# A change to a kernel

A Trainium2 kernel in raw Bass. Each change is traced through the code before it is run; then its result is given, and at the end why.

## The inputs

From the reference program:

~~~python
D_MODEL = 1024
BATCH = 1
SEQ = 512
DEPTH = 2
N_MEM = 256
BLOCK_Q = 128
MIX_WIDTH = D_MODEL
MEM_WIDTH = D_MODEL // 4
MAIN_WIDTH = MIX_WIDTH - MEM_WIDTH
MEM_HEADS = 4
MEM_DIM = MEM_WIDTH // MEM_HEADS
MLA_V = 64
MLA_HEADS = MAIN_WIDTH // MLA_V
MLA_NOPE = 64
MLA_ROPE = 32
MLA_QK = MLA_NOPE + MLA_ROPE
Q_LORA = 384
KV_LORA = 256
ROPE_THETA = 10000.0
MAX_POS_OFFSET = 4096
FOX_DIM = 64
FOX_HEADS = MAIN_WIDTH // FOX_DIM
EPS = 1e-6
N_A = (DEPTH + 1) // 2
N_B = DEPTH // 2
A_IN = Q_LORA + KV_LORA + MLA_ROPE + MEM_WIDTH + MIX_WIDTH
B_IN = 3 * MAIN_WIDTH + FOX_HEADS + MEM_WIDTH + MIX_WIDTH
CHUNK = 64
HGRN_BLOCK = 16
SB_BLOCK = 128
N_EVEN = (DEPTH + 1) // 2
N_ODD = DEPTH // 2
A_HEADS = 4
A_DK = 128
A_DV = 128
A_QK = A_HEADS * A_DK
A_V = A_HEADS * A_DV
B_HEADS = 4
B_HD = 128
B_WIDTH = B_HEADS * B_HD
P_EVEN = 2 * A_QK + 2 * A_V + 3 * B_WIDTH
MIX_EVEN = A_V + B_WIDTH
C_HEADS = 8
C_DQK = 64
C_DV = 128
C_QK = C_HEADS * C_DQK
C_V = C_HEADS * C_DV
def setup_inputs(seed=0):
    out = dict(first_inputs(seed))
    for name, value in second_inputs(seed + 1).items():
        if name != "x":
            out[name + "_2"] = value
    return out
def setup_inputs(seed=0):
    import zlib
    import numpy as np
    out = dict(_drawn_inputs(seed))
    spreads = {}
    factors = {'norm_pre': 2.839,
     'norm_post': 4.898,
     'mem_norm': 8.0,
     'q_norm_a': 6.825,
     'kv_norm_a': 4.431,
     'ada_b_2': 2.892,
     'norm_mix_g_2': 8.0,
     'norm_ffn_g_2': 8.0,
     'hgrn_norm_g_2': 8.0,
     'odd_conv_b_2': 64.0,
     'odd_norm_g_2': 64.0,
     'ffn_conv_b_2': 21.402,
     'final_g_2': 8.195,
     'odd_conv_w_2': 5.505}
    for name, (base, spread) in spreads.items():
        noise = np.random.default_rng([zlib.crc32(name.encode()), seed]).standard_normal(out[name].shape)
        drawn = base * np.exp(spread * noise) if base else spread * noise
        out[name] = jnp.asarray(drawn.astype(out[name].dtype))
    for name, factor in factors.items():
        out[name] = (out[name] * factor).astype(out[name].dtype)
    return out
~~~

## The kernel

This version passes the check below. Parts that the changes do not touch are left out, as marked.

~~~python
from contextlib import ExitStack
import numpy as np
import concourse.bass as bass
from concourse import mybir
P = 128
S = 512
NB = S // P
D = 1024
KT = D // P
M = 256
DEPTH = 2
EPS = 1e-6
HEADS = 12
MEM_HEADS = 4
Q_LORA, KV_LORA, ROPE, NOPE = 384, 256, 32, 64
MLA_SCALE = float(NOPE + ROPE) ** -0.5
HD = 64
# ... lines 18 to 23 left out
RING = 3
SPLIT = 2
CHUNK = 256
ROT = 6
# ... lines 28 to 32 left out
AX_X = mybir.AxisListType.X
# ... lines 34 to 38 left out
WIDE = [S - P * j for j in range(NB)]
OFF = [0, 512, 896, 1152]
PACK = sum(WIDE)
TRI_BANK = [(0, 0), (1, 0), (2, 0), (2, 256)]
VEC_ROWS = {}
# ... lines 44 to 55 left out
SPLIT_AT, _at = {}, 0
# ... lines 57 to 59 left out
    SPLIT_AT[_n] = _at
    _at += _k
C_ID, C_ONE, C_NINCL, C_NONE, C_CAUSAL, C_ROT, C_FREQ = 0, 128, 256, 384, 512, 640, 672
# ... lines 63 to 83 left out
    before = np.where(t <= s, -1e30, 0.0).astype(np.float32)
    return np.concatenate([c, m.reshape(P, -1), before], axis=1)
def weight_plan(a):
# ... lines 87 to 91 left out
    def add(chunks, per=0):
# ... lines 93 to 104 left out
    kv = a["w_kv_up_a"][0].rearrange("(t p) (h n) -> p t h n", p=P, n=NOPE + HD)
    add([("kv_up", kv[:, :, :, 0:NOPE], 2, MAIN), ("kv_up", kv[:, :, :, NOPE:NOPE + HD], 2, MAIN)])
    add(k8("out_a", a["w_out"][0], 0, D), 3)
    w = a["w_in_b"][0]
    add(k8("in_b.f", w, 3 * MAIN, 3 * MAIN + P) + k8("in_b.v", w, 2 * MAIN, 3 * MAIN)
        + k8("in_b.qm", w, 2316, 2572) + k8("in_b.gate", w, 2572, 3596) + k8("in_b.q", w, 0, MAIN)
        + k8("in_b.k", w, MAIN, 2 * MAIN), 15)
# ... lines 112 to 123 left out
            half = (hi - lo) // 2
            for c in range(0, D, CHUNK):
                add([(f"ffn{l}.out", v[:, t:t + half, c:c + CHUNK], half, CHUNK) for t in (lo, lo + half)],
                    int(l == 0 and lo == 0))
    ffn(0)
    assert not ada
    w = a["odd_w_in_2"][0]
    add(k8("odd.gates", w, 3008, 3088) + k8("odd.qk", w, 0, 1024) + k8("odd.v", w, 1024, 2048)
        + k8("odd.og", w, 2048, 3072))
# ... lines 133 to 138 stand in the diff
    def wait_ge(self, sem, value):
        if self.seen.get(sem.name, 0) < value:
            self.eng.wait_ge(sem, value)
            self.seen[sem.name] = value
class Chain:
    def __init__(self, eng, sem):
        self.eng, self.sem, self.n = eng, sem, 0
    def step(self, ins):
        ins.then_inc(self.sem, 1)
        self.n += 1
    def settle(self):
        self.eng.wait_ge(self.sem, self.n)
    def link(self, ins):
        self.step(ins)
        self.settle()
def two_block_kernel(nc, a, out):
    plan = weight_plan(a)
    landing = []
    for n, (_, src, kt, _) in enumerate(plan):
        landing.append((landing[n - RING] if n >= RING else 0) + 16 * (kt if len(src.shape) == 4 else 1))
    with ExitStack() as ctx:
# ... lines 160 to 163 left out
        banks = [ctx.enter_context(nc.psum_tensor(f"bank{n}", [P, S], F32)) for n in range(8)]
# ... lines 165 to 169 left out
        identb = sb("identb", [P, P], BF16)
        causal = sb("causal", [P, P], BF16)
# ... lines 172 to 180 left out
        mx = sb("mx", [P, 2, NB])
        nmx = sb("nmx", [P, 2, NB])
        rsum = sb("rsum", [P, 2, NB])
# ... lines 184 to 194 left out
        ident = consts[:, C_ID:C_ID + P]
# ... lines 196 to 202 left out
        km = at("km", 112, DEPTH, 2, M)
# ... lines 204 to 215 left out
        qf, kf = at("qf", 0, HEADS, S), at("kf", 24, HEADS, S)
        v1 = at("v1", 48, NB, MAIN)
        gate = at("gate", 60, KT, S)
        qm = at("qm", 76, 2, S)
        probs = at("probs", 80, 2, PACK)
        probsT = at("probsT", 90, 2, 4, S)
# ... lines 222 to 269 left out
        emptied = {"act": sem("emptied_by_act"), "dve": sem("emptied_by_dve"),
# ... lines 271 to 273 left out
        wh_ready, wl_ready, w_part = sem("weights_high_part"), sem("weights_low_part"), sem("chunk_part_used")
        xh_ready, xl_ready, scaled = sem("high_part"), sem("low_part"), sem("normed")
        x_ready, x_added = sem("x_tile_ready"), sem("x_added_by_dve")
        ada_done, ada_summed = sem("ada_partial"), sem("ada_summed")
        cs_ready, mod_ready, const_ready = sem("silu_c_ready"), sem("mod_ready"), sem("bf16_constants")
        nmx_ready, rinv_ready, probs_ready = sem("neg_max_ready"), sem("inverse_sum_ready"), sem("probs_ready")
# ... lines 280 to 283 left out
        frows_set = sem("unit_rows_set")
# ... lines 285 to 296 left out
        post_scaled, mem_normed, cq_normed = sem("post_scaled"), sem("mem_normed"), sem("cq_normed")
        conv_ready, gelu_ready = sem("conv_ready"), sem("gelu_ready")
        stored, out_normed = sem("stored"), sem("out_normed")
        tiles, index, chunks, rotation = [], {}, [], []
        released, tile_chunk, mark = [], [], {}
        def wait_emptied(eng, key):
            _, owner, nth, _ = tiles[index[key]]
            eng.wait_ge(emptied[owner], nth + 1)
        def load_vectors(eng, queue):
            for name, (tile, row, k) in list(VEC_ROWS.items())[queue::2]:
                base, _, l = name.partition("/")
                src = a[base][int(l)] if l else a[base]
                if len(src.shape) > 1:
                    dims = " ".join("abc"[:len(src.shape)])
                    src = src.rearrange(f"{dims} -> ({dims})")
                eng.dma_start(vec_tok[row:row + k, tile, :], src.rearrange("(r p) -> r p", p=P)).then_inc(
# ... lines 313 to 315 left out
        def _(eng):
# ... lines 317 to 319 left out
            def bank(key, owner):
                if len(rotation) >= ROT:
                    _, who, nth, _ = tiles[rotation[-ROT]]
                    pe.wait_ge(emptied[who], nth + 1)
                rotation.append(len(tiles))
                return opened(key, owner, banks[(len(rotation) - 1) % ROT])
            def side(key, owner, last):
                if last is None:
                    pe.wait_ge(ssq_taken, counts["hn"])
                else:
                    wait_emptied(pe, last)
                return opened(key, owner, ssq_bank)
# ... lines 332 to 337 left out
            def done(ins):
                ins.then_inc(filled, 1)
            def chunk(stage):
# ... lines 341 to 349 left out
                pe.wait_ge(wl_ready, m + 1)
# ... lines 351 to 353 left out
            def ada_sums(lag):
                while counts["sum"] < counts["ada"] - lag:
# ... lines 356 to 359 left out
                    for half in range(2):
                        mm = eng.matmul(mod_bank[:, 2 * j + half:2 * j + half + 1],
                                        acc[:, j % ACC, half * P:(half + 1) * P], ones[:, 0:1], start=True, stop=True)
                    mm.then_inc(ada_summed, 1)
                    counts["sum"] += 1
            def three(o, ws, cols, xs, k, toks, first, last, swap=False):
                for i, (a_, b_) in enumerate(((0, 0), (0, 1), (1, 0))):
                    w, xx = ws[a_][:, k, cols], xs[b_][:, k, toks]
                    l_, r_ = (xx, w) if swap else (w, xx)
                    mm = eng.matmul(o, l_, r_, start=(first and i == 0), stop=(last and i == 2))
                return mm
            def features(key, owner, ws, cols, xs, kts, ready, n=S):
                b = bank(key, owner)
                for k in range(kts):
                    pe.wait_ge(xl_ready, SPLIT_AT[ready] + k + 1)
                    mm = three(b[0:cols.stop - cols.start, 0:n], ws, cols, xs, k, slice(0, n), k == 0, k == kts - 1)
                done(mm)
            def tokens(key, owner, ws, cols, xs, kts, blk, ready):
                b = bank(key, owner)
                pe.wait_ge(xl_ready, SPLIT_AT[ready] + kts)
                for k in range(kts):
                    mm = three(b[:, 0:cols.stop - cols.start], ws, cols, xs, k, slice(blk * P, (blk + 1) * P),
# ... lines 382 to 401 left out
            def wide(keys, owner, ws, xs, kts, ready, n=S):
                bs = [bank(key, owner) for key in keys]
                for k in range(kts):
                    pe.wait_ge(xl_ready, SPLIT_AT[ready] + k + 1)
                    for t, b in enumerate(bs):
                        mm = three(b[:, 0:n], ws, slice(t * P, (t + 1) * P), xs, k, slice(0, n), k == 0, k == kts - 1)
# ... lines 408 to 442 left out
            for n in range(VEC_TILES):
                rows = max(r + k for t, r, k in VEC_ROWS.values() if t == n)
# ... lines 445 to 480 left out
            b = bank(("krot",), "dve")
            wait_emptied(pe, ("kr",))
            done(eng.matmul(b[ropes, :], rot, kr[ropes, :], start=True, stop=True))
            project("in_a.gate", 4, "act", "x_a", xa, lag=1)
            h = 0
            for _ in range(2):
                m, ws = chunk("q_up")
                for j in range(6):
                    features(("q", h), "act", ws, slice(96 * j, 96 * (j + 1)), cqs, 3, "cq")
                    if h >= 1:
                        rotate = h - 1
                        b = bank(("qrot", rotate), "dve")
                        wait_emptied(pe, ("q", rotate))
                        done(eng.matmul(b[ropes, :], rot, qf[ropes, rotate, :], start=True, stop=True))
                    h += 1
                chunk_done(m)
            b = bank(("qrot", HEADS - 1), "dve")
            wait_emptied(pe, ("q", HEADS - 1))
            done(eng.matmul(b[ropes, :], rot, qf[ropes, HEADS - 1, :], start=True, stop=True))
# ... lines 500 to 502 left out
            chunk_done(m)
            m, ws = chunk("kv_up")
            for c in range(2):
                for blk in range(NB):
                    tokens(("v", c, blk), "act", ws, slice(384 * c, 384 * (c + 1)), ckvs, 2, blk, "ckv")
            chunk_done(m)
            mark["att0"] = len(released)
            def attention(l):
                def scores(h):
# ... lines 512 to 547 stand in the diff
                        v = v1[:, j, h * HD:(h + 1) * HD] if h < HEADS else vm[:, l, j, (h - HEADS) * HD:(h - HEADS + 1) * HD]
                        mm = eng.matmul(o[:, first:S], v, probsT[:, par, j, first:S], start=(j == 0), stop=(j == nk - 1))
                    done(mm)
                for h in range(16 + 2):
                    if h < 16:
                        scores(h)
                    if 1 <= h <= 16:
                        transposes(h - 1)
                    if h >= 2:
                        apply(h - 2)
            pe.wait_ge(const_ready, 4)
            pe.wait_ge(kf_ready, 16)
            pe.wait_ge(rope_done, HEADS)
# ... lines 561 to 574 left out
            m, ws = chunk("in_b.f")
            features(("f",), "act", ws, slice(0, P), xb, KT, "x_b")
# ... lines 577 to 584 left out
            for s in range(3):
                wait_emptied(pe, ("in_b.v", s, NB - 1))
            pe.wait_ge(frows_moved, 16 * 2 * HEADS)
# ... lines 588 to 593 left out
            def level(name, lhs, rhs):
                for h in range(HG_HEADS):
                    b = bank(name + (h,), "dve")
                    for j in range(NB):
                        c = slice(j * P, (j + 1) * P)
                        mm = eng.matmul(b[:, c], lhs[:, h, c], rhs[:, h, c], start=(j == 0), stop=(j == NB - 1),
                                        skip_group_check=True)
# ... lines 601 to 607 left out
            def outer(n):
                pe.wait_ge(hx_ready, n + 1)
                for h in range(HG_HEADS):
                    b = bank(("lv", n, h), "dve")
                    X = hx[n % 2]
# ... lines 613 to 616 left out
                    for i, (keys, at_col, toks) in enumerate(pairs):
                        mm = eng.matmul(b[:, at_col:at_col + toks.stop - toks.start], X[:, h, keys], X[:, h, toks],
# ... lines 619 to 622 left out
            for name in ("ga", "qb", "kb"):
                for c in range(2):
                    m, ws = chunk("even." + name)
                    for t in range(2):
# ... lines 627 to 629 left out
                        if steps and (name, c, t) != ("ga", 0, 0):
                            step = steps.pop(0)
# ... lines 632 to 637 left out
            for h in range(HG_HEADS):
# ... lines 639 to 645 left out
                eng.matmul(b[:, 3 * P:S], va[:, 2, hs], at_1[:, h, P:2 * P], start=False, stop=False,
                           skip_group_check=True)
                eng.matmul(b[:, M:S], va[:, 0, hs], at_2[:, h, 0:M], start=False, stop=False, skip_group_check=True)
                done(eng.matmul(b[:, M:S], va[:, 1, hs], at_2[:, h, M:S], start=False, stop=True,
                                skip_group_check=True))
            def stick_scores(h):
                wait_emptied(pe, ("even.kb", 3))
                for j in range(3):
                    zs[h % 2][j] = bank(("z", h, j), "scores")
                    for i in range(j, NB):
                        nb, c0 = TRI_BANK[i]
                        if nb == j:
                            mm = eng.matmul(zs[h % 2][j][:, c0:c0 + WIDE[i]], kb[:, h, i * P:(i + 1) * P],
                                            qb[:, h, i * P:S], start=(c0 == 0), stop=(i == NB - 1 or j < 2),
                                            skip_group_check=True)
                    done(mm)
            def stick_later_keys(h):
                pe.wait_ge(soft_masked, h + 1)
                sp = soft[h % 2]
                for j in range(NB):
                    src = sp[:, OFF[j]:OFF[j] + WIDE[j]]
# ... lines 667 to 669 left out
                    mm = eng.matmul(zs[h % 2][nb][:, c0:c0 + WIDE[j]], nincl, src, start=False, stop=(j == NB - 1),
                                    skip_group_check=True)
                    for i in range(j):
                        nb, c0 = TRI_BANK[i]
                        lo = c0 + (j - i) * P
                        mm = eng.matmul(zs[h % 2][nb][:, lo:lo + WIDE[j]], nones, src, start=False,
                                        stop=(j == NB - 1), skip_group_check=True)
                mm.then_inc(stick_sums, 1)
            def stick_apply(h):
                b = side(("so", h), "act", ("so", h - 1) if h else ("hs", HG_HEADS - 1))
                wait_emptied(pe, ("z", h, 2))
                for j in range(NB):
                    mm = eng.matmul(b[:, j * P:S], vb[:, j, h * P:(h + 1) * P],
# ... lines 683 to 710 left out
            def out_second(stage, parts, xs, ready, last=True):
                for c in range(4):
                    bs = [bank(stage + (2 * c + t,), "dve") for t in range(2)]
                    k0 = 0
                    for i in range(parts):
# ... lines 716 to 718 left out
                        for k in range(kt):
                            pe.wait_ge(xl_ready, SPLIT_AT[ready] + k0 + k + 1)
                            for t, b in enumerate(bs):
                                first, end = k0 + k == 0, (i == parts - 1 and k == kt - 1)
                                for j, (a_, b_) in enumerate(((0, 0), (0, 1), (1, 0))):
                                    mm = eng.matmul(b[:, :], ws[a_][:, k, t * P:(t + 1) * P], xs[b_][:, k0 + k, :],
# ... lines 725 to 728 left out
                        if i < parts - 1:
                            mm.then_inc(w_part, 1)
# ... lines 731 to 765 left out
            def ml_weights(h):
# ... lines 767 to 772 left out
                rows = slice(64 * (h % 2), 64 * (h % 2) + 64)
                for j in range(3):
                    b = bank(("qk", h, j), "dve")
                    for i in range(j, NB):
                        nb, c0 = TRI_BANK[i]
                        if nb == j:
                            mm = eng.matmul(b[:, c0:c0 + WIDE[i]], qkc[rows, 4 + h // 2, i * P:(i + 1) * P],
                                            qkc[rows, h // 2, i * P:S], start=(c0 == 0), stop=(i == NB - 1 or j < 2),
                                            skip_group_check=True)
                    done(mm)
            def ml_apply(h):
                W = dec[h % 2]
                bd = bank(("den", h), "dve")
                wait_emptied(pe, ("qk", h, 2))
                for j in range(NB):
                    mm = eng.matmul(bd[:, j * P:S], ones, W[:, OFF[j]:OFF[j] + WIDE[j]], start=(j == 0),
# ... lines 789 to 791 left out
                for j in range(NB):
                    mm = eng.matmul(bn[:, j * P:S], vo[:, j, h * P:(h + 1) * P], W[:, OFF[j]:OFF[j] + WIDE[j]],
                                    start=(j == 0), stop=(j == NB - 1))
                done(mm)
            def ml_squares(h):
                b = bank(("ms", h), "dve")
                pe.wait_ge(sq_heads, HG_HEADS + h + 1)
                done(eng.matmul(b[:, :], ones, hsq[:, h % 4, :], start=True, stop=True))
            pe.wait_ge(qk_silu, KT)
            wait_emptied(pe, ("odd.og", KT - 1))
# ... lines 802 to 811 left out
            for half in range(2):
                for j in range(NB):
                    b = bank(("out", j, half), "dve")
                    pe.wait_ge(out_normed, KT // 2 * (half + 1))
                    for k in range(4):
                        t = eng.transpose(b[:, k * P:(k + 1) * P], out_n[:, 4 * half + k, j * P:(j + 1) * P], ident)
                    done(t)
            assert len(chunks) == len(plan)
        def take(eng, key, owner):
            n = index[key]
            assert tiles[n][1] == owner
            eng.wait_ge(filled, n + 1)
            return tiles[n][3]
        def peek(eng, key):
# ... lines 826 to 844 stand in the diff
            eng.dma_start(consts[:, :], a["const_f32"][:, 0:C_COLS]).then_inc(loaded_c, 16)
            eng.dma_start(m_tok[:], a["mem"][0].rearrange("(b p) d -> p b d", p=P)).then_inc(loaded_m, 16)
            eng.dma_start(x_tok[:], a["x"][0].rearrange("(b p) d -> p b d", p=P)).then_inc(loaded_x, 16)
            eng.dma_start(masks_f[:], a["const_f32"][:, C_COLS:]).then_inc(loaded_masks, 16)
            for n, (name, src, kt, cols) in enumerate(plan):
                if n >= RING:
                    user = chunks[n - RING]
                    sp.wait_ge({"pe": wl_ready, "ada": ada_done}[user], chunks[:n - RING + 1].count(user))
                dst = ring[:, n % RING, 0:kt * cols].rearrange("p (t n) -> p t n", t=kt)
                if len(src.shape) == 4:
                    for t in range(kt):
                        eng.dma_start(dst[:, t, :].rearrange("p (h n) -> p h n", h=HEADS), src[:, t]
                                      ).then_inc(landed[n % RING], 16)
                    continue
                eng.dma_start(dst, src).then_inc(landed[n % RING], 16)
# ... lines 860 to 866 left out
        def _(eng):
# ... lines 868 to 871 left out
            pe_at = [n for n, c in enumerate(plan) if c[0] != "ada"]
            load_vectors(eng, 0)
            eng.dma_start(bf[0:HEADS, 0:1], a["b_f"].rearrange("a h -> h a")).then_inc(loaded_p, 16)
            eng.dma_start(bf[0:16, 1:2], a["odd_gate_b_2"].rearrange("a h -> h a")).then_inc(loaded_p, 16)
            eng.dma_start(pos_i[ropes, :], a["positions"][0].partition_broadcast(ROPE)).then_inc(loaded_p, 16)
            def split_weights(upto):
                while used["w"] < min(upto, len(released)):
# ... lines 879 to 884 left out
                    eng.activation(wh[:, m % SPLIT, 0:w], ring[:, n % RING, 0:w], ACT.Copy).then_inc(wh_ready, 1)
                    used["w"] += 1
            def empty(key, out, func=ACT.Copy, part=None, owner="act", **kw):
                split_weights(tile_chunk[index[key]] + 2)
                b = take(act, key, owner)
                eng.activation(out, b[:, :] if part is None else b[part], func, **kw).then_inc(emptied[owner], 1)
            def high(src, dst, sem_in=None, value=0):
                if sem_in is not None:
                    act.wait_ge(sem_in, value)
                eng.activation(dst, src, ACT.Copy).then_inc(xh_ready, 1)
# ... lines 895 to 898 left out
            def square(src, t=None):
# ... lines 900 to 902 left out
                eng.activation(sq[:, i % 2, :], src, ACT.Square).then_inc(sq_ready, 1)
# ... lines 904 to 942 left out
            for t in range(5):
                dst = cq[:, t, :] if t < 3 else ckv[:, t - 3, :]
                empty(("cq", t), dst)
            empty(("kr",), kr[ropes, :], part=(ropes, slice(0, S)))
            for t in range(2):
                empty(("in_a.qm", t), qm[:, t, :])
# ... lines 949 to 962 left out
            for h in range(HEADS):
                empty(("q", h), qf[0:96, h, :], part=(slice(0, 96), slice(0, S)))
            for h in range(0, HEADS, 2):
                split_weights(tile_chunk[index[("k", h)]] + 2)
                b = take(act, ("k", h), "act")
                eng.activation(kf[0:NOPE, h, :], b[0:NOPE, :], ACT.Copy)
                eng.activation(kf[0:NOPE, h + 1, :], b[NOPE:P, :], ACT.Copy).then_inc(emptied["act"], 1)
            act.wait_ge(rope_done, HEADS)
            for c in range(2):
                for blk in range(NB):
                    empty(("v", c, blk), v1[:, blk, 384 * c:384 * (c + 1)], part=(slice(0, P), slice(0, 384)))
            def attention(l):
                split_weights(mark[f"att{l}"] + 2)
# ... lines 976 to 993 stand in the diff
                for t in range(KT):
                    wait_emptied(act, ("o", l, 2 * t + 1))
                    high(gate[:, t, :], ys[0][:, t, :])
                for t in range(KT):
                    split_weights(tile_chunk[index[(stage, t)]] + 2)
                    b = take(act, (stage, t), "act")
                    square(b[:, :], t)
                    eng.activation(o1[:, t, :], b[:, :], ACT.Copy).then_inc(emptied["act"], 1)
                split_weights(tile_chunk[index[(stage, KT - 1)]] + 3)
# ... lines 1003 to 1012 left out
            def log_of(z, rows, sem_out):
                chain.link(eng.activation(rows, z, ACT.Abs))
                chain.link(eng.activation(rows, rows, ACT.Exp, scale=-1.0))
                eng.activation(rows, rows, ACT.Ln, bias=1.0).then_inc(sem_out, 1)
            act.wait_ge(loaded_p, 48)
            empty(("f",), frow[0:HEADS, 0, :], ACT.Identity, part=(slice(0, HEADS), slice(0, S)), bias=bf[0:HEADS, 0:1])
            wait_emptied(act, ("f",))
            log_of(frow[0:HEADS, 0, :], frow[0:HEADS, 1, :], f_log)
            half_bank = (slice(0, P), slice(0, CHUNK))
            for s in range(3):
                for b in range(NB):
                    empty(("in_b.v", s, b), v1[:, b, CHUNK * s:CHUNK * (s + 1)], part=half_bank)
            for t in range(2):
                empty(("in_b.qm", t), qm[:, t, :])
# ... lines 1027 to 1033 stand in the diff
                        eng.dma_start(kf[HD + 1:HD + 2, h, :], frow[h:h + 1, 4, :]).then_inc(frows_moved, 16)
            for name, dst, scale in (("in_b.q", qf, HD ** -0.5), ("in_b.k", kf, 1.0)):
                if dst is kf:
                    act.wait_ge(frows_moved, 16 * 2 * HEADS)
                for t in range(6):
                    split_weights(tile_chunk[index[(name, t)]] + 2)
                    b = take(act, (name, t), "act")
                    eng.activation(dst[0:HD, 2 * t, :], b[0:HD, :], ACT.Copy, scale=scale)
                    eng.activation(dst[0:HD, 2 * t + 1, :], b[HD:P, :], ACT.Copy, scale=scale
                                   ).then_inc(emptied["act"], 1)
# ... lines 1044 to 1046 left out
            def shift(l, part, tmp, dst):
                for t in range(KT):
# ... lines 1049 to 1051 left out
                    eng.activation(dst[0][:, t, :], tmp[:, t % 2, :], ACT.Identity, bias=mod[:, col:col + 1]
# ... lines 1053 to 1055 left out
            eng.activation(lbt[:, 1, :], lbt[:, 0, :], ACT.Exp).then_inc(lb_exp, 1)
            for t in range(4):
                empty(("even.qa", t), hq[:, t, :])
            for t in range(4):
                split_weights(tile_chunk[index[("even.fa", t)]] + 2)
                b = take(act, ("even.fa", t), "act")
                eng.activation(pf[:, t, :], b[:, :], ACT.Sigmoid)
                eng.activation(hk[:, t, :], b[:, :], ACT.Sigmoid, scale=-1.0).then_inc(emptied["act"], 1)
# ... lines 1064 to 1074 left out
            for h in range(HG_HEADS):
                b = take(act, ("ho", h), "act")
                eng.activation(hq[:, h, :], b[:, :], ACT.Square).then_inc(sq_heads, 1)
                eng.activation(hk[:, h, :], b[:, :], ACT.Copy).then_inc(emptied["act"], 1)
            def stick_logs(h):
# ... lines 1080 to 1087 left out
                eng.activation(lnb[:], lnb[:], ACT.Ln, bias=1.0).then_inc(soft_log, 1)
# ... lines 1089 to 1161 left out
            eng.activation(grow[7][0:8, :], grow[6][0:8, :], ACT.Exp, scale=-1.0).then_inc(floor_rows, 1)
# ... lines 1163 to 1177 left out
            for h in range(ML_HEADS):
# ... lines 1179 to 1181 left out
                for j in range(NB):
                    ins = eng.activation(dec[h % 2][:, OFF[j]:OFF[j] + WIDE[j]], b[:, j * P:S], ACT.Relu,
                                         bias=ngcol[:, j, h:h + 1])
                ins.then_inc(emptied["act"], 1)
                wait_emptied(act, ("mb", h))
                eng.activation(dec[h % 2][:], dec[h % 2][:], ACT.Exp, scale=-1.0).then_inc(dec_exp, 1)
# ... lines 1188 to 1207 left out
        def _(eng):
# ... lines 1209 to 1212 left out
            def ada_steps(count):
                for _ in range(count):
# ... lines 1215 to 1223 left out
                    for k in range(1, KT):
                        ins = eng.scalar_tensor_tensor(out=s, in0=w[:, k, :], scalar=cs[:, k:k + 1], in1=s,
# ... lines 1226 to 1228 left out
                        else:
                            ins.then_inc(ada_done, 1)
                    used["ada"] += 1
            def add_squares(pair):
                i = used["squares"]
                dve.wait_ge(sq_ready, i + 2)
                if pair == 0:
                    ins = eng.tensor_tensor(sq_sum[:, :], sq[:, i % 2, :], sq[:, (i + 1) % 2, :], ALU.add)
                else:
                    dve.wait_ge(sq_added, used["pairs"])
                    chain.link(eng.tensor_tensor(sq_sum[:, :], sq_sum[:, :], sq[:, i % 2, :], ALU.add))
                    ins = eng.tensor_tensor(sq_sum[:, :], sq_sum[:, :], sq[:, (i + 1) % 2, :], ALU.add)
                ins.then_inc(sq_added, 1)
# ... lines 1242 to 1260 left out
            def low(src, dst, shift=None):
# ... lines 1262 to 1265 left out
                if shift is None:
                    eng.tensor_tensor(lo, src, hi, ALU.subtract).then_inc(xl_ready, 1)
                else:
                    eng.scalar_tensor_tensor(out=lo, in0=src, scalar=shift, in1=hi, op0=ALU.add, op1=ALU.subtract
                                             ).then_inc(xl_ready, 1)
# ... lines 1271 to 1273 left out
            def normed_split(gains, tmp, dst, shifts=None, summed=False):
# ... lines 1275 to 1281 left out
                for t, g in enumerate(gains):
                    if t >= 2:
                        dve.wait_ge(xl_ready, used["x"])
# ... lines 1285 to 1289 left out
            def empty(key, out, part=None):
                b = take(dve, key, "dve")
                eng.tensor_copy(out, b[:, :] if part is None else b[part]).then_inc(emptied["dve"], 1)
# ... lines 1293 to 1296 left out
            for n in range(VEC_TILES):
                rows = max(r + k for t, r, k in VEC_ROWS.values() if t == n)
# ... lines 1299 to 1319 left out
            chain.link(eng.tensor_scalar(cr, sr, float(np.pi / 2), None, ALU.add))
            chain.link(eng.tensor_scalar(tr, cr, float(np.pi), 2 * float(np.pi), ALU.is_gt, ALU.mult))
            chain.link(eng.tensor_tensor(cr, cr, tr, ALU.subtract))
# ... lines 1323 to 1327 left out
            eng.tensor_copy(identb[:, :], ident).then_inc(const_ready, 1)
            eng.tensor_copy(causal[:, :], consts[:, C_CAUSAL:C_CAUSAL + P]).then_inc(const_ready, 1)
# ... lines 1330 to 1333 left out
            def rotate(key, dst, par):
                b = take(dve, key, "dve")
                dve.wait_ge(sin_ready, 2)
                eng.tensor_tensor(rt[ropes, par, :], b[ropes, :], sr, ALU.mult).then_inc(emptied["dve"], 1)
                chain.link(eng.tensor_tensor(rt[ropes, 2 + par, :], dst, cr, ALU.mult))
                wait_emptied(dve, key)
                return eng.tensor_tensor(dst, rt[ropes, par, :], rt[ropes, 2 + par, :], ALU.add)
            dve.wait_ge(xl_ready, used["x"])
            rotate(("krot",), kr[ropes, :], 1).then_inc(kr_ready, 1)
            ada_steps(6)
            for h in range(HEADS):
                if h == 1:
                    dve.wait_ge(kr_ready, 1)
                if h >= 2:
                    dve.wait_ge(rope_done, h - 1)
                rotate(("qrot", h), qf[ropes, h, :], h % 2).then_inc(rope_done, 1)
            def attention(l):
# ... lines 1351 to 1371 stand in the diff
                        rows = slice(HD * (g % 2), HD * (g % 2) + HD)
                        wait_emptied(dve, (("in_a.gate", "in_b.gate")[l], KT - 1))
                        ins = eng.tensor_tensor(gate[rows, g // 2, :], b[rows, :], gate[rows, g // 2, :], ALU.mult)
                        ins.then_inc(emptied["dve"], 1)
            attention(0)
            def out_first(l):
                lows(gate, ys, KT)
                for pair in range(3):
                    ada_steps(1)
# ... lines 1381 to 1391 left out
            def log_sigmoid(z, t, lf, s_log):
                dve.wait_ge(s_log, 1)
                chain.link(eng.scalar_tensor_tensor(out=lf, in0=z, scalar=0.0, in1=t, op0=ALU.min, op1=ALU.subtract))
            wait_emptied(dve, ("f",))
            fr = [frow[0:HEADS, n, :] for n in range(6)]
            log_sigmoid(fr[0], fr[1], fr[2], f_log)
            chain.link(eng.memset(fr[5], 1.0))
            chain.link(eng.tensor_tensor_scan(fr[3], fr[5], fr[2], 0.0, ALU.mult, ALU.add))
# ... lines 1400 to 1430 left out
            def masked(key, n, last=None):
                for h in range(HG_HEADS):
                    if last is not None:
                        wait_emptied(dve, last + (h,))
                    b = take(dve, key + (h,), "dve")
                    mk = masks[:, n * P:(n + 1) * P].unsqueeze(1).to_broadcast([P, NB, P])
                    eng.copy_predicated(at_d[:, h, :].rearrange("p (b t) -> p b t", b=NB), mk,
                                        b[:, :].rearrange("p (b t) -> p b t", b=NB)).then_inc(emptied["dve"], 1)
# ... lines 1439 to 1441 left out
            def level(n):
                half = 1 << n
                X = hx[n % 2]
# ... lines 1445 to 1481 left out
            def head_inverse(key, h, rs):
                b = take(dve, (key, h), "dve")
                eng.tensor_scalar(rs, b[:, :], 1.0 / P, EPS, ALU.mult, ALU.add).then_inc(emptied["dve"], 1)
# ... lines 1485 to 1493 left out
            def softplus(h):
# ... lines 1495 to 1497 left out
                for j in range(3):
# ... lines 1499 to 1501 left out
                    ins = eng.scalar_tensor_tensor(out=soft[h % 2][:, c], in0=b[:, 0:n], scalar=0.0, in1=lnb[:, c],
                                                   op0=ALU.max, op1=ALU.add)
                ins.then_inc(soft_ready, 1)
# ... lines 1505 to 1511 left out
            def out_second(stage, l, part, summed=True):
                for t in range(KT):
                    b = take(dve, stage + (t,), "dve")
                    col = 48 * l + 8 * part + t
                    eng.scalar_tensor_tensor(out=x[:, t, :], in0=b[:, :], scalar=mod[:, col:col + 1],
                                             in1=x[:, t, :], op0=ALU.mult, op1=ALU.add).then_inc(emptied["dve"], 1)
# ... lines 1518 to 1524 left out
            def ffn(l):
# ... lines 1526 to 1539 left out
                for part, (lo, hi) in enumerate(FFN_PARTS):
                    for t0 in range(lo, hi + 1, 2):
# ... lines 1542 to 1549 left out
                        if t0 < hi:
                            for t in (t0, t0 + 1):
                                b = take(dve, ("fg", l, t), "dve")
                                dve.wait_ge(gelu_ready, l * FT + t + 1)
                                dve.wait_ge(xl_ready, used["x"])
                                eng.tensor_tensor(prod[:, t % 2, :], b[:, :], gel[t % 2][:], ALU.mult
                                                  ).then_inc(emptied["dve"], 1)
# ... lines 1557 to 1573 left out
            for t in range(KT):
                wait_emptied(dve, ("odd.qk", t))
# ... lines 1576 to 1578 left out
                for k in range(1, 4):
                    ins = eng.scalar_tensor_tensor(out=u, in0=qk_raw[:, t, k:k + S], scalar=wcol(k, t), in1=u,
# ... lines 1581 to 1583 left out
                    else:
                        ins.then_inc(qk_conv, 1)
            b = take(dve, ("gcol",), "dve")
            eng.tensor_scalar(ngcol.rearrange("p a b -> p (a b)"), b[:, 0:NB * ML_HEADS], -1.0, None, ALU.mult
                              ).then_inc(emptied["dve"], 1)
            for h in range(ML_HEADS + 1):
                if h < ML_HEADS:
                    dve.wait_ge(dec_masked, h + 1)
                    W = dec[h % 2]
                    for j in range(3):
# ... lines 1594 to 1596 left out
                        eng.scalar_tensor_tensor(out=W[:, c], in0=b[:, 0:n], scalar=64.0 ** -0.5, in1=W[:, c],
                                                 op0=ALU.mult, op1=ALU.mult).then_inc(emptied["dve"], 1)
                if h >= 1:
# ... lines 1600 to 1603 left out
                    eng.scalar_tensor_tensor(out=den[:], in0=b[:, :], scalar=-1.0, in1=den[:], op0=ALU.mult, op1=ALU.max
                                             ).then_inc(emptied["dve"], 1)
# ... lines 1606 to 1610 left out
                    eng.tensor_tensor(ho[:, g, :], b[:, :], deni[:], ALU.mult).then_inc(emptied["dve"], 1)
# ... lines 1612 to 1633 left out
        def _(eng):
            pool = Engine(eng)
            low_done = [0]
            pe_at = [n for n, c in enumerate(plan) if c[0] != "ada"]
            def low_weights(upto):
                while low_done[0] < min(upto, len(released)):
                    m = low_done[0]
                    n = pe_at[m]
                    w = plan[n][2] * plan[n][3]
                    pool.wait_ge(wh_ready, m + 1)
                    eng.tensor_tensor(wl[:, m % SPLIT, 0:w], ring[:, n % RING, 0:w],
                                      wh[:, m % SPLIT, 0:w].bitcast(F32), ALU.subtract).then_inc(wl_ready, 1)
                    low_done[0] += 1
            load_vectors(eng, 1)
            low_weights(tile_chunk[index[("in_a.gate", KT - 1)]] + 2)
            peek(pool, ("in_a.gate", KT - 1))
            pool.wait_ge(kr_ready, 1)
            eng.dma_start(kf[ropes, :, :], kr[ropes, :].unsqueeze(1).to_broadcast([ROPE, HEADS, S])
                          ).then_inc(kf_ready, 16)
            def attention(l):
                low_weights(mark[f"att{l}"] + 2)
                for h in range(16):
# ... lines 1656 to 1664 stand in the diff
                for t in range(POOL_ADDS):
                    pool.wait_ge(post_scaled, l * KT + t + 1)
                    eng.tensor_tensor(x[:, t, :], x[:, t, :], o1[:, t, :], ALU.add).then_inc(x_ready, 1)
# ... lines 1668 to 1678 stand in the diff
            pool.wait_ge(xl_ready, SPLIT_AT["x_even"] + KT)
            eng.memset(pb[:, :, :], 1.0).then_inc(hg_set, 1)
            eng.memset(at_d[:, :, :], 0.0).then_inc(hg_set, 1)
            pool.wait_ge(lb_ready, 1)
            for h in range(HG_HEADS):
                low_weights(tile_chunk[index[("even.fa", h)]] + 2)
                wait_emptied(pool, ("even.fa", h))
                eng.tensor_scalar(pf[:, h, :], pf[:, h, :], lbt[:, 3, h:h + 1], lbt[:, 2, h:h + 1], ALU.mult, ALU.add)
                eng.tensor_scalar(hk[:, h, :], hk[:, h, :], lbt[:, 3, h:h + 1], None, ALU.mult).then_inc(hg_ready, 1)
            def triangle(v, op, last):
                for j in range(NB):
                    d = v[:, OFF[j]:OFF[j] + P]
                    ins = eng.affine_select(out=d, in_=d, compare_op=op, fill=0.0, base=0, pattern=[[1, P]],
                                            channel_multiplier=-1)
                ins.then_inc(last, 1)
            low_weights(mark["hgrn"] + 1)
            for h in range(4):
                pool.wait_ge(soft_ready, h + 1)
                triangle(soft[h % 2], ALU.is_gt, soft_masked)
                low_weights(mark["hgrn"] + 2)
            def zero_pads(first):
                pool.wait_ge(scaled, first)
                for n in range(2):
                    ins = eng.memset(a_raw[n][:, 0:2], 0.0)
                ins.then_inc(pads, 1)
            low_weights(tile_chunk[index[("even_out", KT - 1)]] + 3)
            zero_pads(3 * KT + 1)
            low_weights(tile_chunk[index[("ffn0.out", 1, KT - 1)]] + 3)
# ... lines 1707 to 1712 left out
            def gate_head(h):
                wait_emptied(pool, ("num", h))
                wait_emptied(pool, ("odd.og", KT - 1))
# ... lines 1716 to 1738 left out
~~~

## The check

Each version is built for the chip and then run in the instruction-level simulator with its race detector on. The run must end, and the outputs must be finite and agree with the reference within bounds. A version can fail by a data race, a semaphore race, a deadlock, NaN or inf, wrong values, a read of memory that it has not written, or a refusal by the build. The simulator fills memory that was never written with NaN and refuses most reads of bytes that still belong to an earlier tile.

## Change 1, to the kernel above

~~~diff
--- before.py
+++ after.py
@@ -133,6 +133,13 @@
     add(k8("odd_out", a["odd_w_out_2"][0], 0, D))
     ffn(1)
     return plan
+BLOCKS = [(0, 1), (2,), (3,)]
+def keys(h, i):
+    return (i + 1) * P if h < HEADS else M
+def column(h, i):
+    return keys(h, 0) if i == 1 else 0
+def packed(h, i):
+    return P * (i * (i + 1) // 2) if h < HEADS else i * M
 class Engine:
     def __init__(self, eng):
         self.eng, self.seen = eng, {}
@@ -512,36 +519,43 @@
                     if h == HEADS:
                         wait_emptied(pe, (("in_a.qm", "in_b.qm")[l], 1))
                         wait_emptied(pe, ("km", l, 1))
-                    for i in range(NB):
-                        b = bank(("s", l, h, i), "act")
-                        if h < HEADS:
-                            kd, n = (NOPE + ROPE, HD + 2)[l], (i + 1) * P
-                            eng.matmul(b[:, 0:n], qf[0:kd, h, i * P:n], kf[0:kd, h, 0:n], start=True, stop=False)
-                            done(eng.matmul(b[:, i * P:n], identb[:, :], causal[:, :], start=False, stop=True))
-                        else:
-                            g = h - HEADS
-                            rows = slice(HD * (g % 2), HD * (g % 2) + HD)
-                            done(eng.matmul(b[:, 0:M], qm[rows, g // 2, i * P:(i + 1) * P], km[rows, l, g // 2, :],
-                                            start=True, stop=True))
+                    for g, blocks in enumerate(BLOCKS):
+                        b = bank(("s", l, h, g), "act")
+                        for i in blocks:
+                            kd, n, at_col = (NOPE + ROPE, HD + 2)[l], keys(h, i), column(h, i)
+                            first, last = i == blocks[0], i == blocks[-1]
+                            if h < HEADS:
+                                eng.matmul(b[:, at_col:at_col + n], qf[0:kd, h, i * P:n], kf[0:kd, h, 0:n],
+                                           start=first, stop=False, skip_group_check=True)
+                                mm = eng.matmul(b[:, at_col + i * P:at_col + n], identb[:, :], causal[:, :],
+                                                start=False, stop=last, skip_group_check=True)
+                            else:
+                                g_ = h - HEADS
+                                rows = slice(HD * (g_ % 2), HD * (g_ % 2) + HD)
+                                mm = eng.matmul(b[:, at_col:at_col + n], qm[rows, g_ // 2, i * P:(i + 1) * P],
+                                                km[rows, l, g_ // 2, :], start=first, stop=last,
+                                                skip_group_check=True)
+                        done(mm)
                 def transposes(h):
                     par = h % 2
-                    for i in range(NB):
-                        nk = i + 1 if h < HEADS else 2
-                        po = 128 * (i * (i + 1) // 2) if h < HEADS else i * M
-                        b = bank(("t", l, h, i), "dve" if i % 2 else "act")
-                        if i < NB - 1:
-                            pe.wait_ge(probs_ready, (l * 16 + h) * (NB - 1) + i + 1)
+                    for g, blocks in enumerate(BLOCKS):
+                        b = bank(("t", l, h, g), "dve" if g == 2 else "act")
+                        if g < 2:
+                            pe.wait_ge(probs_ready, (l * 16 + h) * (NB - 1) + blocks[-1] + 1)
                         else:
                             pe.wait_ge(last_ready, l * 16 + h + 1)
-                        for j in range(nk):
-                            t = eng.transpose(b[:, j * P:(j + 1) * P], probs[:, par, po + j * P:po + (j + 1) * P], ident)
+                        for i in blocks:
+                            for j in range(keys(h, i) // P):
+                                src = packed(h, i) + j * P
+                                to = column(h, i) + j * P
+                                t = eng.transpose(b[:, to:to + P], probs[:, par, src:src + P], ident)
                         done(t)
                 def apply(h):
                     par = h % 2
-                    b = bank(("o", l, h), "dve")
+                    b = side(("o", l, h), "dve", ("o", l, h - 1) if h else None)
                     o = b[HD * par:HD * par + HD, :]
-                    for i in range(NB):
-                        wait_emptied(pe, ("t", l, h, i))
+                    for g in range(3):
+                        wait_emptied(pe, ("t", l, h, g))
                     nk = NB if h < HEADS else 2
                     for j in range(nk):
                         first = j * P if h < HEADS else 0
@@ -826,19 +840,18 @@
             n = index[key]
             eng.wait_ge(filled, n + 1)
             return tiles[n][3]
-        def transposed(eng, who, l, h, odd, owner):
+        def transposed(eng, who, l, h, owner):
             par = h % 2
-            for i in range(odd, NB, 2):
-                nk = i + 1 if h < HEADS else 2
-                b = take(who, ("t", l, h, i), owner)
+            for g in (0, 1) if owner == "act" else (2,):
+                b = take(who, ("t", l, h, g), owner)
                 if h >= 2:
                     peek(who, ("o", l, h - 2))
-                src = b[:, 0:nk * P].rearrange("p (j q) -> p j q", q=P)
-                dst = probsT[:, par, 0:nk, i * P:(i + 1) * P]
-                if owner == "act":
-                    eng.activation(dst, src, ACT.Copy).then_inc(emptied[owner], 1)
-                else:
-                    eng.tensor_copy(dst, src).then_inc(emptied[owner], 1)
+                for i in BLOCKS[g]:
+                    nk, c = keys(h, i) // P, column(h, i)
+                    src = b[:, c:c + nk * P].rearrange("p (j q) -> p j q", q=P)
+                    dst = probsT[:, par, 0:nk, i * P:(i + 1) * P]
+                    ins = eng.activation(dst, src, ACT.Copy) if owner == "act" else eng.tensor_copy(dst, src)
+                ins.then_inc(emptied[owner], 1)
         @block.sync
         def _(eng):
             sp = Engine(eng)
@@ -976,18 +989,20 @@
                 for h in range(16 + 1):
                     if h < 16:
                         par = h % 2
-                        for i in range(NB):
-                            n = (i + 1) * P if h < HEADS else M
-                            po = P * (i * (i + 1) // 2) if h < HEADS else i * M
-                            scale = (MLA_SCALE, 1.0)[l] if h < HEADS else HD ** -0.5
-                            b = take(act, ("s", l, h, i), "act")
-                            act.wait_ge(nmx_ready, (l * 16 + h) * NB + i + 1)
+                        scale = (MLA_SCALE, 1.0)[l] if h < HEADS else HD ** -0.5
+                        for g, blocks in enumerate(BLOCKS):
+                            b = take(act, ("s", l, h, g), "act")
+                            act.wait_ge(nmx_ready, (l * 16 + h) * 3 + g + 1)
                             if h >= 2:
-                                peek(act, ("t", l, h - 2, NB - 1))
-                            eng.activation(probs[:, par, po:po + n], b[:, 0:n], ACT.Exp, bias=nmx[:, par, i:i + 1],
-                                           scale=scale, accum_out=rsum[:, par, i:i + 1]).then_inc(emptied["act"], 1)
+                                peek(act, ("t", l, h - 2, 2))
+                            for i in blocks:
+                                n, c, po = keys(h, i), column(h, i), packed(h, i)
+                                ins = eng.activation(probs[:, par, po:po + n], b[:, c:c + n], ACT.Exp,
+                                                     bias=nmx[:, par, i:i + 1], scale=scale,
+                                                     accum_out=rsum[:, par, i:i + 1])
+                            ins.then_inc(emptied["act"], 1)
                     if h >= 1:
-                        transposed(eng, act, l, h - 1, 0, "act")
+                        transposed(eng, act, l, h - 1, "act")
             attention(0)
             def out_first(l):
                 stage = ("out_a", "out_b")[l]
@@ -1027,7 +1042,7 @@
             for t in range(KT):
                 empty(("in_b.gate", t), gate[:, t, :], ACT.Silu)
                 if t >= 2:
-                    act.wait_ge(frows_set, 2)
+                    act.wait_ge(frows_set, 32)
                     act.wait_ge(frows_ready, 1)
                     for h in (2 * t - 4, 2 * t - 3):
                         eng.dma_start(qf[HD:HD + 1, h, :], frow[h:h + 1, 3, :]).then_inc(frows_moved, 16)
@@ -1351,21 +1366,24 @@
                 for h in range(16 + 2):
                     par = h % 2
                     if h < 16:
-                        for i in range(NB):
-                            n = (i + 1) * P if h < HEADS else M
-                            scale = (MLA_SCALE, 1.0)[l] if h < HEADS else HD ** -0.5
-                            b = peek(dve, ("s", l, h, i))
-                            chain.link(eng.reduce_max(mx[:, par, i:i + 1], b[:, 0:n], AX_X))
-                            eng.tensor_scalar(nmx[:, par, i:i + 1], mx[:, par, i:i + 1], -scale, None, ALU.mult
+                        scale = (MLA_SCALE, 1.0)[l] if h < HEADS else HD ** -0.5
+                        for g, blocks in enumerate(BLOCKS):
+                            b = peek(dve, ("s", l, h, g))
+                            for i in blocks:
+                                c = column(h, i)
+                                chain.step(eng.reduce_max(mx[:, par, i:i + 1], b[:, c:c + keys(h, i)], AX_X))
+                            chain.settle()
+                            group = slice(blocks[0], blocks[-1] + 1)
+                            eng.tensor_scalar(nmx[:, par, group], mx[:, par, group], -scale, None, ALU.mult
                                               ).then_inc(nmx_ready, 1)
-                        wait_emptied(dve, ("s", l, h, NB - 1))
+                        wait_emptied(dve, ("s", l, h, 2))
                         eng.reciprocal(rinv[:, par, :], rsum[:, par, :]).then_inc(rinv_ready, 1)
                         dve.wait_ge(rinv_ready, l * 16 + h + 1)
-                        po, n = (6 * P, S) if h < HEADS else (3 * M, M)
+                        po, n = packed(h, NB - 1), keys(h, NB - 1)
                         w = probs[:, par, po:po + n]
                         eng.tensor_scalar(w, w, rinv[:, par, NB - 1:NB], None, ALU.mult).then_inc(last_ready, 1)
                     if 1 <= h <= 16:
-                        transposed(eng, dve, l, h - 1, 1, "dve")
+                        transposed(eng, dve, l, h - 1, "dve")
                     if h >= 2:
                         g = h - 2
                         b = take(dve, ("o", l, g), "dve")
@@ -1656,9 +1674,7 @@
                     par = h % 2
                     pool.wait_ge(rinv_ready, l * 16 + h + 1)
                     for i in range(NB - 1):
-                        n = (i + 1) * P if h < HEADS else M
-                        po = P * (i * (i + 1) // 2) if h < HEADS else i * M
-                        w = probs[:, par, po:po + n]
+                        w = probs[:, par, packed(h, i):packed(h, i) + keys(h, i)]
                         eng.tensor_scalar(w, w, rinv[:, par, i:i + 1], None, ALU.mult).then_inc(probs_ready, 1)
             def add_x(l):
                 low_weights(tile_chunk[index[(("out_a", "out_b")[l], KT - 1)]] + 2)
@@ -1668,11 +1684,11 @@
                 low_weights(tile_chunk[index[(("out_a", "out_b")[l], KT - 1)]] + 3)
             attention(0)
             add_x(0)
-            low_weights(tile_chunk[index[("in_b.v", 0, 0)]] + 2)
-            pool.wait_ge(wl_ready, low_done[0])
-            eng.memset(qf[HD:HD + 2, :, :], 1.0).then_inc(frows_set, 1)
-            eng.memset(kf[HD:HD + 2, :, :], 1.0).then_inc(frows_set, 1)
-            pool.wait_ge(frows_set, 2)
+            pool.wait_ge(xl_ready, SPLIT_AT["x_b"] + KT)
+            for t in (qf, kf):
+                eng.dma_start(t[HD:HD + 2, :, :].rearrange("p h s -> p (h s)").rearrange("p (r c) -> p r c", c=P),
+                              a["const_f32"][0:2 * HEADS * NB, C_ONE:C_ONE + P].rearrange("(p r) c -> p r c", p=2)
+                              ).then_inc(frows_set, 16)
             attention(1)
             add_x(1)
             low_weights(mark["att1"] + 6)
~~~

### Trace

1. Hunks in order.
   - `BLOCKS`, `keys`, `column` and `packed` are new module names.
   - PE `scores` uses three PSUM tiles per head instead of four. `transposes` uses three. `apply` moves from the rotating banks to `ssq_bank` through `side`.
   - `transposed` now walks groups: ACT takes 0 and 1, DVE takes 2.
   - ACT's Exp loop and DVE's max loop are grouped, with `nmx_ready` counting 3 per head.
   - ACT waits `frows_set` for 32.
   - Pool's scaling uses the helpers.
   - Pool's unit rows of `qf`/`kf` come by two DMAs after `xl_ready`, replacing two memsets and their waits.

2. Do the columns fit? For h < 12, block 0 takes columns 0:128. Block 1 has `column` = 128 and `keys` = 256, so 128:384. Block 2 takes 0:384 and block 3 takes 0:512. Memory heads: group 0 holds 0:256 and 256:512, the others 0:256. Nothing exceeds 512 fp32 or overlaps. `packed` gives 0, 128, 384, 768, or 0, 256, 512, 768; the largest end is 1280 = `PACK`.

3. Accumulation in group 0. Block 0's matmul has `start=True`, which clears the whole bank's bits, and the causal matmul adds on 0:128. Block 1's matmul has `start=False` on 128:384, where the bits are clear, so it overwrites. Its causal matmul covers `at_col+i*P` = 256 to 384 and adds on set bits. The Trainium skill's PSUM page gives this as a working idiom: `first_mm` only on the first matmul issued there, disjoint columns. All four matmuls are in PE order and no second start comes between. Memory head: start on 0:256, then overwrite on 256:512. The values match the old separate banks.

4. Transposes into a shared bank accumulate nothing, so repeated clearing of bits is harmless. Group 0 writes 0:128, then 128:256 and 256:384. The readers take `c:c + nk*P`: 0:128 and 128:384. Every column read was written.

5. Rotation. The order is s(0,0..2), s(1,0..2), t(0,0..2), s(2,0..2), t(1,0..2). With `ROT` 6, s(h,g) reuses the bank of s(h-1,g) from h=2 as far back as t intervenes: six before s(2,0) is s(1,0), and six before t(1,0) is t(0,0). t(0,0) is six after s(0,0). PE trip h therefore waits for what ACT and DVE finish in trip h-1. Can they finish? ACT's Exp of head h-1 needs `nmx_ready` from DVE trip h-1 and t(h-3,2) from PE trip h-2. ACT's copy of t(h-2,·) needs PE trip h-1. DVE needs the same trips. No wait points forward. At the tail, h=16 has transposes(15) and h=17 has apply(15), matched by DVE's 18 trips.

6. Owner counts. PE opens act tiles as s(h,0), s(h,1), s(h,2), t(h-1,0), t(h-1,1). ACT empties three scores, then groups `(0, 1)`, in that order. PE opens dve tiles t(h-1,2), then o(h-2); DVE empties in that order. Each tile has one increment, after the inner loop. For group 0 that increment sits on the second ACT instruction only; ScalarE is strict FIFO, and both instructions precede it.

7. `nmx_ready`: DVE increments once per group, 48 per layer. ACT waits `(l*16+h)*3+g+1`: head 0 waits 1, 2, 3, and head 15 of layer 1 waits 94, 95, 96. Within group 0 two `chain.step` reductions write `mx` columns 0 and 1. `chain.settle()` waits for both before `tensor_scalar` reads the slice, so the same-engine read-after-write is closed. ACT begins reading the bank only after `nmx_ready`, so DVE and ACT do not collide on it.

8. Could `nmx`, `rsum` or `rinv` be overwritten early at head h+2? DVE waited for s(h,2) emptied in trip h, covering all of ACT's Exps for h. DVE's reciprocal of h completed (`rinv_ready`) before `nmx` of h+2. Pool reads `rinv` of h before its `probs_ready`. PE waits for 3 of those in group 1 before t(h,2) fills, and ACT peeks t(h,2) before Exp h+2, which precedes DVE's next reciprocal in that parity. All are ordered.

9. `probs_ready`: Pool gives three per head. PE waits `blocks[-1] + 1`: 2 for group 0, covering blocks 0 and 1, and 3 for group 1. Group 2 waits `last_ready`. Every source slice is scaled before its transpose.

10. `probsT`: each writer peeks o(h-2) before overwriting that parity. `apply` waits all three t tiles emptied. ACT writes blocks 0, 1, 2 and DVE block 3, so columns 0:512 are covered.

11. Is `ssq_bank` free for `o`? For h ≥ 1 `side` waits for o(h-1) emptied, incremented by DVE's gate multiply in the preceding trip, so PE writes and DVE reads never meet. PE reaches apply(h) only after DVE could take o(h-1), with no cycle. For h=0 it waits `ssq_taken` at `counts["hn"]`; the counting lines are left out. Independently, earlier norm sums feed the normed inputs whose `xl_ready` the projections waited on before attention.

12. What of the first norm sum after attention? ACT waits `("o", l, 2*t+1)` up to o(l,15), then `high`; DVE's lows follow, and PE's output projection waits on `xl_ready`. The squares come from that projection. The last read of `o` is therefore before the next write of `ssq_bank`. Rotating tiles after attention use `rotation[-ROT]`, now t tiles, with valid owners.

13. Pool's unit rows. The removed waits are `low_weights(in_b.v +2)`, `wl_ready` and the local `frows_set` 2. Does the new wait on `x_b` starve anyone? `add_x(0)` ends with the low part two chunks past the last out_a chunk, in_b.f and the first in_b.v. The old call wanted one more chunk, whose split slot is that of in_b.f, released only after `features(("f",), ...)` had waited for all of `x_b`. The old code thus passed the same point before its memsets, and the new wait is met no later. Low parts resume in `attention(1)`; the DMAs depend on nothing there.

14. Is writing earlier a hazard? Layer 0's reads of `qf`/`kf` precede `x_b` through o, the projection and the norm. Scratch of the norm is read by `high` and `low` before `xl_ready` is full, and Pool's own reads of `o1` feed `x`. Other overlays at 0 to 48 are in left-out lines, but q and k are later written there while `xb` is live.

15. Shapes: the destination is 2 partitions × 6144, split as 48 × 128. The source has 2·12·4 = 96 of the constant rows and columns 128:256, the `C_ONE` region, giving 2 × 48 × 128. The partition is dim 0. Arena spacing makes `qf` and `kf` 4 bytes per element; a float32r destination counts as a cast, which the Trainium skill's DMA page permits from GpSimd. Two DMAs add 16 each and the wait is for 32 in full, so no partial count is trusted. ACT then overwrites `qf` row 64 and `kf` row 65, and PE waits `frows_moved` 384, which carries the order for the other rows.

16. Names: `keys` in `wide` and in `outer` is local to those functions. DVE's `g` is reassigned after the group loop.

17. No fault is found. The riskiest access is `o` in `ssq_bank`, closed by the wait on o(h-1) and by ACT's wait on o(l,15); next is the row DMA, closed by the wait for 32. Residual doubt lies in left-out overlays and in `counts["hn"]`. The expected result is a pass.

Verdict before the run: it passes the check (chance of passing: 86 in 100).

### Result

The version passed the check.

## Why change 1 passed

A near version failed with a data race:

~~~text
RaceCondition: Single-core race (core 0)
WRITE(qf_75) without proper synchronization with prior op READ(o1_82) which is Pool instruction #85, but this WRITE is only synchronized with Pool instructions through #83. The current op is SDMA packets on SWDGE queue 0 (qPoolDynamic) engines 0,1 (#10 on engine 0).
Prior Instruction I-15786 :  PL TensorTensor wait:S[post_scaled]>=1 out=[dt.float32@x_set:[[4096, 128], [1, 512]]] in=[dt.float32@x_set:[[4096, 128], [1, 512]], dt.float32@o1_82_set:[[4096, 128], [1, 512]]] op=AluOpType.add  update:S[x_tile_ready]++1
[cut]
~~~

From that version to this one:

~~~diff
--- before.py
+++ after.py
@@ -1685,4 +1685,5 @@
             attention(0)
             add_x(0)
+            pool.wait_ge(xl_ready, SPLIT_AT["x_b"] + KT)
             for t in (qf, kf):
                 eng.dma_start(t[HD:HD + 2, :, :].rearrange("p h s -> p (h s)").rearrange("p (r c) -> p r c", c=P),
~~~

The easiest place to break was the new row fill on Pool. The first of the two `eng.dma_start(t[HD:HD + 2, :, :]...` calls writes `qf`, whose bytes overlap those of `o1`, and Pool itself reads `o1` shortly before in `eng.tensor_tensor(x[:, t, :], x[:, t, :], o1[:, t, :], ALU.add).then_inc(x_ready, 1)`. The near run names this pair: the DMA's WRITE(qf_75) against READ(o1_82) by Pool instruction #85 (I-15786), with synchronization only through #83. Program order on Pool does not make the DMA wait for the add to complete. By the GPSIMD page, completion gates what waits on the semaphore and does not hold back the next Pool instruction.

The only differing line is `pool.wait_ge(xl_ready, SPLIT_AT["x_b"] + KT)`. The low parts of `x_b` come from the updated `x`, so the full count likely implies that the adds signalled by `x_ready` have completed. The consumers of `x_ready` for this norm are left out, but the pass agrees.

The kernel before the change had `pool.wait_ge(wl_ready, low_done[0])` ahead of its memsets. That waited for Pool's own later subtraction. On the reader side, `act.wait_ge(frows_set, 32)` takes both DMAs in full.

On a chip. No chip run of this version is shown, and a pass in the simulator leaves that open.

The trace in hindsight. The forecast was right. Step 14 decided it: "Pool's own reads of `o1` feed `x`" is the chain the near version lacked, though the step never says that Pool order alone would not cover the DMA. Step 17 is false in "the row DMA, closed by the wait for 32": that wait orders ACT after the fill. The overwrite of `o1` is closed by the wait on `xl_ready` at `SPLIT_AT["x_b"] + KT`. The counts of 94, 95, 96 for `nmx_ready`, 96 constant rows and 384 for `frows_moved` recount correctly. Steps 11 and 14 rested partly on left-out lines (`counts["hn"]`, the overlays, the consumers of `x_ready`); the pass settles these doubts for the checker. Step 13 is sound on deadlock, but does not name the removed `wl_ready` wait as the old guard.

To carry over. When Pool memsets over reused bytes become DMAs issued from Pool, list every earlier reader and writer of those bytes, Pool's own included, and find a completion wait or an explicit drain that covers each before the DMA is issued. A wait on the DMA's own semaphore protects only what comes after it.
